# A change to a kernel

A Trainium2 kernel in raw Bass. Each change is traced through the code before it is run; then its result is given, and at the end why.

## The inputs

From the reference program:

~~~python
D_MODEL = 1024
BATCH = 1
SEQ = 512
DEPTH = 1
CHUNK = 64
EPS = 1e-6
N_BRANCH = 2
CONV_DIM = D_MODEL
CONV_WIDTH = 3
SSM_EXPAND = 2
D_SSM = SSM_EXPAND * D_MODEL
SSM_HEAD_DIM = 64
SSM_HEADS = D_SSM // SSM_HEAD_DIM
SSM_GROUPS = 8
SSM_STATE = 128
SSM_CONV_WIDTH = 4
SSM_CONV_DIM = D_SSM + 2 * SSM_GROUPS * SSM_STATE
DT_MIN = 1e-3
DT_MAX = 1e-1
D_FF = 4 * D_MODEL
N_MOD = 6
N_HEADS_A = 8
HEAD_DIM_A = 64
N_IDX_HEADS = 16
IDX_DIM = 64
TOPK_MAX = 256
N_HEADS_B = 8
QK_NOPE_DIM = 64
QK_ROPE_DIM = 32
V_DIM_B = 64
Q_LORA = 384
KV_LORA = 256
D_MIX = N_HEADS_A * HEAD_DIM_A + N_HEADS_B * V_DIM_B
D_FF_2 = 2816
ROPE_THETA = 10000.0
Q_BLOCK = 128
PROJ_SIZES = (
    N_HEADS_A * HEAD_DIM_A,
    HEAD_DIM_A,
    HEAD_DIM_A,
    N_IDX_HEADS * IDX_DIM,
    IDX_DIM,
    N_IDX_HEADS,
    Q_LORA,
    KV_LORA,
    QK_ROPE_DIM,
)
D_PROJ = sum(PROJ_SIZES)
_drawn_inputs = setup_inputs
def setup_inputs(seed=0):
    out = dict(first_inputs(seed))
    for name, value in second_inputs(seed + 1).items():
        if name != "x":
            out[name + "_2"] = value
    return out
def setup_inputs(seed=0):
    import zlib
    import numpy as np
    out = dict(_drawn_inputs(seed))
    spreads = {}
    factors = {'ssm_conv_b': 8.0,
     'd_skip': 4.972,
     'g_q_lat_2': 5.78,
     'g_kv_lat_2': 3.131,
     'g_ffn2_2': 3.033}
    for name, (base, spread) in spreads.items():
        noise = np.random.default_rng([zlib.crc32(name.encode()), seed]).standard_normal(out[name].shape)
        drawn = base * np.exp(spread * noise) if base else spread * noise
        out[name] = __import__('jax').numpy.asarray(drawn.astype(out[name].dtype))
    for name, factor in factors.items():
        out[name] = (out[name] * factor).astype(out[name].dtype)
    return out
~~~

## The kernel

This version passes the check below. Parts that the changes do not touch are left out, as marked.

~~~python
from contextlib import ExitStack, contextmanager
import numpy as np
import concourse.bass as bass
from concourse import mybir
F32 = mybir.dt.float32
F32R = mybir.dt.float32r
ALU = mybir.AluOpType
ACT = mybir.ActivationFunctionType
AX_X = mybir.AxisListType.X
P = 128
T = 512
TB = T // P
D = 1024
KB = D // P
UC = 256
UNIT = KB * UC
# ... lines 17 to 22 left out
RH = HEADS // GROUPS
# ... lines 24 to 32 left out
D_FF_2 = 2816
NH, HD = 8, 64
IDX_HEADS = 16
TOPK = 128
ROPE = 32
QH = HD + ROPE
LATB = 5
C_KA, C_QI, C_KI, C_LAT, C_KR = 512, 640, 1664, 1744, 2384
# ... lines 41 to 50 stand in the diff
STEPS = NALL + 6
B_TURN, B_FIRST, B_EVERY = 38, 40, 3
A_TURN = {46: 0, 54: 1, 62: 2}
SOFF = {1: 0, 2: 256, 3: 640}
def item(i):
    if i < NLAT:
        h, q = divmod(i, TB)
    else:
        q, h = divmod(i - NLAT, NH)
    return h, q, (q + 1) * P
class Tally:
    def __init__(self, name):
        self.name, self.base, self.per, self.i, self.local = name, 0, 0, None, 0
    def add(self, n=1):
        self.local += n
    def now(self, more=0):
        v = self.base + self.local + more
        return v + self.per * self.i if self.i is not None and self.per else v
# ... lines 69 to 76 left out
def turns(eng, n, tallies, per):
    for name in per:
        tallies[name]
    with eng.Fori(0, n) as i:
        for t in tallies.all.values():
            t.base, t.local, t.i, t.per = t.base + t.local, 0, i, per.get(t.name, 0)
        yield i
    wrong = {t.name: t.local for t in tallies.all.values() if t.local != t.per}
    assert not wrong, f"a turn moves {wrong}"
    for t in tallies.all.values():
        t.base, t.local, t.i, t.per = t.base + t.per * n, 0, None, 0
def r32(ap):
    return ap.bitcast(F32)
def build(nc, a, out):
    ctx = ExitStack()
    with ctx:
        def sem(name):
            return ctx.enter_context(nc.semaphore(name))
        def fixed(name, shape, dt=F32):
            return ctx.enter_context(nc.sbuf_tensor(name, shape, dt))
        raw = [fixed(f"raw{s}", [P, UNIT]) for s in range(2)]
        whi = [fixed(f"whi{s}", [P, UNIT], F32R) for s in range(2)]
        wlo = [fixed(f"wlo{s}", [P, UNIT], F32R) for s in range(2)]
        xT = fixed("xT", [P, KB, T])
        sq = fixed("sq", [P, 2, T])
        ss = fixed("ss", [P, T])
        rinv = fixed("rinv", [P, T])
        ident = fixed("ident", [P, P])
        triu = fixed("triu", [P, P])
        ones = fixed("ones", [P, P])
# ... lines 107 to 113 left out
        modT = fixed("modT", [P, 6, KB])
        coef = fixed("coef", [P, KB])
        epsT = fixed("epsT", [P, 1])
        dskip = fixed("dskip", [XB, 2])
        warm = fixed("warm", [P, 1])
        ln1T, ln2T = v2T[:, 0:8], v2T[:, 8:16]
        badaT, cT = v2T[:, 16:64], v2T[:, 64:72]
# ... lines 121 to 123 left out
        G = [ctx.enter_context(nc.psum_tensor(f"G{b}", [P, T], F32)) for b in range(4)]
        X = [ctx.enter_context(nc.psum_tensor(f"X{b}", [P, T], F32)) for b in range(4)]
        def phase(*specs):
            with ExitStack() as st:
                return [st.enter_context(nc.sbuf_tensor(s[0], s[1], s[2] if len(s) > 2 else F32)) for s in specs]
        split_a = (("ahi", [P, KB, T], F32R), ("alo", [P, KB, T], F32R))
        def after_a(tag, *specs):
            return phase(*((n + tag, s, d) for n, s, d in split_a), *specs)[2:]
# ... lines 132 to 137 left out
            ("sm", [P, TB, P]), ("seg", [P, RH, T]), ("bc", [P, RH, T]), ("states", [P, 3, GW]),
            ("yf", [P, 2, T]), ("yhi", [P, 2, T], F32R), ("ylo", [P, 2, T], F32R),
            ("dts", [P, 6, TB, HEADS]), ("dtw", [P, 2, HEADS]))
        ytok = xw
        acT = ss
        DT, AC, EAC, TOEND, EEND, TMP = range(6)
        (_, bhi, blo, braw0, braw1, _, qc, ccs, pb, badacc) = after_a(
            "_c", ("pacc_c", [P, KB, T]), ("bhi", [P, KB, T], F32R), ("blo", [P, KB, T], F32R), ("braw0", [P, UNIT]),
# ... lines 146 to 157 stand in the diff
            ("qaF", [P, 4, T]), ("kaF", [P, T]), ("kiF", [P, T]), ("va", [P, TB, HD]), ("wix", [P, TB, IDX_HEADS]),
            ("score", [P, 1152]), ("tab64", [P, 2, TB, HD]), ("tab32", [P, 2, TB, ROPE]), ("qtok", [P, TB, 4 * QH]),
            ("rtmp", [P, T]), ("vt", [P, TB, D // 2]), ("rl", [P, 2, T]), ("biasM", [P, T]),
            ("rtok", [P, 2, TB]), ("sm1", [P, 8]), ("nmx", [P, 16]), ("sums", [P, 16]), ("rec", [P, 16]),
            ("m8", [P, 8]))
        (lat, _, lhi, llo) = after_a("_l", ("lat", [P, TB, LATB * P]), ("lat_pad", [P, 4 * P * NH - TB * LATB * P]),
                                     ("lhi", [P, LATB, T], F32R), ("llo", [P, LATB, T], F32R))
        kk = rl[:, 0, :].rearrange("p (b n) -> p b n", b=TB)
        krt = triu[:].rearrange("p (b n) -> p b n", b=TB)
        nmask = v1
        (_, _, _, _, _, xg, r4, xout) = after_a(
            "_x", ("hhi_x", [P, KB, T], F32R), ("hlo_x", [P, KB, T], F32R), ("gs_x", [P, 2, T]), ("rr_x", [P, T]),
            ("gf_x", [P, KB]), ("xg", [P, KB, T]), ("r4", [P, TB]), ("xout", [P, TB, D]))
        pw = [sq[:, 0, :], sq[:, 1, :], ss[:], rinv[:]]
        vec_landed, x_landed = sem("vec_landed"), sem("x_landed")
        landed = [sem(f"landed{s}") for s in range(2)]
        ada_landed = [sem(f"ada_landed{s}") for s in range(2)]
        first_landed = [sem(f"first_landed{u}") for u in range(8)]
        tab_landed = sem("tab_landed")
        hi_split, lo_split = sem("hi_split"), sem("lo_split")
        tile_done = sem("tile_done")
        g_free = [sem(f"g_free{b}") for b in range(4)]
        aux_done = sem("aux_done")
        x_free = [sem(f"x_free{b}") for b in range(4)]
        gone = sem("gone")
        dve_step, act_step = sem("dve_step"), sem("act_step")
        vec_ready = sem("vec_ready")
        x_ready = sem("x_ready")
        sq_ready, ss_added, rt_ready = sem("sq_ready"), sem("ss_added"), sem("rt_ready")
        val_ready, val_hi = sem("val_ready"), sem("val_hi")
        act_ready = sem("act_ready")
        ada_acc, ada_used = sem("ada_acc"), sem("ada_used")
        dskip_ready = sem("dskip_ready")
        sg_ready, sg_used = sem("sg_ready"), sem("sg_used")
        c_ready = sem("c_ready")
        gf_ready, fx_ready = sem("gf_ready"), sem("fx_ready")
        gr_ready = sem("gr_ready")
        prep_a, prep_v = sem("prep_a"), sem("prep_v")
        acT_ready = sem("acT_ready")
        pre_ready, cv_ready, xf_ready = sem("pre_ready"), sem("cv_ready"), sem("xf_ready")
        xw_ready = sem("xw_ready")
        seg_ready, exp_ready, m_ready = sem("seg_ready"), sem("exp_ready"), sem("m_ready")
        st_ready, ytok_ready, yf_ready = sem("st_ready"), sem("ytok_ready"), sem("yf_ready")
        act_saved, bc_landed = sem("act_saved"), sem("bc_landed")
        k_ready, fm_ready = sem("k_ready"), sem("fm_ready")
        rl_ready, rl_used = sem("rl_ready"), sem("rl_used")
        lat_ready, lat_sum, lat_done = sem("lat_ready"), sem("lat_sum"), sem("lat_done")
        pool_done = sem("pool_done")
# ... lines 206 to 211 stand in the diff
        def cols(w):
            return w.rearrange("(k p) n -> p k n", p=P)
        w_in, w_conv, w_o = cols(a["w_in"][0]), cols(a["w_conv_out"][0]), cols(a["w_o"][0])
        w_ssm = a["w_ssm_out"][0].rearrange("(g b p) n -> p g b n", p=P, b=2)
        w_up, w_down = cols(a["w_up"][0]), cols(a["w_down"][0])
        w_ada = cols(a["w_ada"][0])
        ffn = [[cols(a[f"w{j}_{n}_2"][0]) for n in ("gate", "up", "down")] for j in (1, 2)]
        w_in2, w_uq, w_ukv, w_out = (cols(a[n][0]) for n in ("w_in_2", "w_uq_2", "w_ukv_2", "w_out_2"))
        def unit(t, k=KB, n=UC):
            return t[:, 0:k * n].rearrange("p (k n) -> p k n", k=k)
        block = ctx.enter_context(nc.Block())
        @block.sync
        def _(sp):
            t = Tallies()
            slot = [0]
            started = [0]
            def load(*pieces, k=KB, n=UC):
                s = slot[0]
                slot[0] ^= 1
                if started[0] >= 2:
                    sp.wait_ge(lo_split, t["n"].now(-1))
                started[0] += 1
                at = 0
                for src in pieces:
                    w = src.shape[-1]
                    dst = unit(raw[s], k, n)[:, :, at:at + w]
                    sp.dma_start(dst, src).then_inc(landed[s], 16)
                    at += w
                t["n"].add()
            def load_ada(buf, dst, unit_no):
                sp.wait_ge(ada_used, t["ada"].now(-1))
                sp.dma_start(unit(dst), w_ada[:, :, bass.ds(unit_no * UC, UC)]).then_inc(ada_landed[buf], 16)
                t["ada"].add()
# ... lines 245 to 304 left out
            def out_load(g):
                sl = slot[0]
                slot[0] ^= 1
                sp.wait_ge(lo_split, t["n"].now(-1))
# ... lines 309 to 319 left out
            with turns(sp, 2, t, {"n": 2, "ada": 2}) as i:
                for m in range(2):
                    load(w_in[:, :, bass.ds(C_GL + D + (2 * i + m) * UC, UC)])
                sp.wait_ge(tile_done, TILES_SCAN)
                for m in range(2):
                    load_ada(m, braw[m], 8 + 2 * i + m)
            with turns(sp, 2, t, {"n": 2, "ada": 2}) as i:
                load(w_in[:, :, bass.ds(C_CC + 2 * UC + i * UC, UC)])
                load(w_in[:, :, bass.ds(C_CX + 2 * UC + i * UC, UC)])
                for m in range(2):
                    load_ada(m, braw[m], 12 + 2 * i + m)
            with turns(sp, 2, t, {"n": 2, "ada": 2}) as i:
                for m in range(2):
                    load(w_in[:, :, bass.ds(C_CB + (2 * i + m) * UC, UC)])
                for m in range(2):
                    load_ada(m, braw[m], 16 + 2 * i + m)
# ... lines 336 to 348 stand in the diff
                    load(w_down[:, bass.ds(i * KB, KB), j * UC:(j + 1) * UC])
            def swiglu(w):
                gate, up, down = w
                with turns(sp, 2, t, {"n": 12}) as i:
                    for j in range(4):
                        load(gate[:, :, bass.ds(i * D + j * UC, UC)])
                        load(up[:, :, bass.ds(i * D + j * UC, UC)])
# ... lines 356 to 366 left out
            sp.wait_ge(tile_done, TILES_BEFORE_MIX2)
            sp.dma_start(tab64[:, 0], a["cos64"].rearrange("(b p) n -> p b n", p=P)).then_inc(tab_landed, 16)
            sp.dma_start(tab64[:, 1], a["sin64"].rearrange("(b p) n -> p b n", p=P)).then_inc(tab_landed, 16)
            sp.dma_start(tab32[:, 0], a["cos32"].rearrange("(b p) n -> p b n", p=P)).then_inc(tab_landed, 16)
            sp.dma_start(tab32[:, 1], a["sin32"].rearrange("(b p) n -> p b n", p=P)).then_inc(tab_landed, 16)
            sp.dma_start(nmask[:], a["nmask"]).then_inc(tab_landed, 16)
# ... lines 373 to 390 left out
        def _(pe):
            t = Tallies()
            slot = [0]
            def next_unit():
                s = slot[0]
                slot[0] ^= 1
                t["n"].add()
                pe.wait_ge(lo_split, t["n"].now())
                return s
            def take_g(b):
                used = t[f"g{b}"]
                if used.i is not None or used.now() != 0:
                    pe.wait_ge(g_free[b], used.now())
                used.add()
                return G[b]
            def take_x(b):
                used = t[f"x{b}"]
                if used.i is not None or used.now() != 0:
                    pe.wait_ge(x_free[b], used.now())
                used.add()
                return X[b]
            def fm_tile(s, m, rh, rl, k=KB, n=UC, b=None, each=None):
                bank = take_g(2 * s + m if b is None else b)
                wh, wl = unit(whi[s], k, n), unit(wlo[s], k, n)
                f = slice(m * P, (m + 1) * P)
                for j in range(k):
                    if each is not None:
                        pe.wait_ge(act_ready, each.now(j + 1))
                    pe.matmul(bank[:], wh[:, j, f], rh[:, j, :], start=(j == 0), stop=False)
# ... lines 420 to 425 stand in the diff
                    fm_tile(s, m, rh, rl, k, each=each if m == 0 else None)
            def tok_part(dst, s, b, k, n, rh, rl, width=None, each=None):
                wh, wl = unit(whi[s], k, width or n), unit(wlo[s], k, width or n)
                tk = slice(b * P, (b + 1) * P)
                for j in range(k):
                    if each is not None:
                        pe.wait_ge(act_ready, each.now(j + 1))
# ... lines 433 to 436 left out
            def tok_unit(n=UC, each=None):
                s = next_unit()
                for half in range(2):
# ... lines 440 to 443 left out
                    last.then_inc(tile_done, 1)
            def column_sum():
                t["ss"].add(KB - 1)
                bank = take_x(1)
                pe.wait_ge(ss_added, t["ss"].now())
                pe.matmul(bank[:], ones[:], ss[:], start=True, stop=True).then_inc(aux_done, 1)
            def operand(n):
                t["op"].add(n)
                pe.wait_ge(act_ready, t["op"].now())
# ... lines 453 to 464 left out
            def ada_columns(at, acc=badacc):
                b = t["ada"].local % 2
                t["ada"].add()
                pe.wait_ge(ada_acc, t["ada"].now())
                for m in range(2):
                    last = pe.matmul(X[3][:, bass.ds(at + m, 1)], acc[:, b, m * P:(m + 1) * P],
                                     ones[:, 0:1], start=True, stop=True)
                last.then_inc(ada_used, 1)
# ... lines 473 to 489 left out
            for b in range(TB):
                last = tok_part(bank[:, b * HEADS:(b + 1) * HEADS], s, b, KB, HEADS, ahi, alo,
                                each=t["op"] if b == 0 else None)
# ... lines 493 to 589 left out
            pe.wait_ge(ss_added, t["ss"].now())
            pe.matmul(bank[:], ones[:], ss[:], start=True, stop=True).then_inc(aux_done, 1)
# ... lines 592 to 597 left out
            both = {"n": 2, "g0": 1, "g1": 1, "g2": 1, "g3": 1}
# ... lines 599 to 601 left out
                    ada_columns(16 + 4 * i + 2 * m)
            for first in (24, 32):
                with turns(pe, 2, t, {**both, "ada": 2}) as i:
                    for m in range(2):
                        fm_unit(ahi, alo)
                        ada_columns(first + 4 * i + 2 * m)
            operand(KB)
            with turns(pe, 4, t, both):
# ... lines 610 to 619 stand in the diff
                for j in range(3 if last else 4):
                    fm_unit(hhi, hlo, k, each=t["op"] if j == 0 else None)
                if last:
                    s = next_unit()
                    fm_tile(s, 0, hhi, hlo, k)
                    for j in range(4):
                        turn_out(j)
                    fm_tile(s, 1, hhi, hlo, k)
                t["op"].add(k)
            def turn_out(k):
                pe.wait_ge(xg_ready, k + 1)
                for b in range(TB):
                    bank = take_x(b) if k % 4 == 0 else X[b]
# ... lines 633 to 644 stand in the diff
                s = next_unit()
                fm_tile(s, 0, ahi, alo)
                t["ss"].add(KB - 1)
                bank, bank2 = take_x(1), take_x(0) if twice else None
                pe.wait_ge(ss_added, t["ss"].now())
                pe.matmul(bank[:], ones[:], ss[:], start=True, stop=True).then_inc(aux_done, 1)
                if twice:
                    pe.matmul(bank2[:], ones[:], rr[:], start=True, stop=True).then_inc(aux_done, 1)
# ... lines 653 to 661 left out
            def tok_parts(n=UC, after=None, each=None):
                s = next_unit()
                for half in range(2):
                    bank = take_g(half)
                    for c in range(2):
                        b = 2 * half + c
                        last = tok_part(bank[:, c * UC:c * UC + n], s, b, KB, n, ahi, alo, UC, each if b == 0 else None)
                        if c:
                            last.then_inc(tile_done, 1)
# ... lines 671 to 734 left out
            def values(i):
                h, q, _ = item(i)
# ... lines 737 to 823 left out
            pe.wait_ge(ss_added, t["ss"].now())
            pe.wait_ge(xg_ready, KB)
            for b in range(TB):
                cut = slice(b * P, (b + 1) * P)
                pe.matmul(bank[:, b:b + 1], ss[:, cut], ones[:, 0:1], start=True, stop=False)
                last = pe.matmul(bank[:, b:b + 1], sq[:, 1, cut], ones[:, 0:1], start=False, stop=True)
            last.then_inc(aux_done, 1)
            turn_out(7)
        @block.scalar
# ... lines 833 to 843 stand in the diff
            def tile():
                t["tile"].add()
                act.wait_ge(tile_done, t["tile"].now())
            def aux():
                t["aux"].add()
                act.wait_ge(aux_done, t["aux"].now())
            def link(ins):
                t["step"].add()
                ins.then_inc(act_step, 1)
                act.wait_ge(act_step, t["step"].now())
            def squares():
                for k in range(KB):
                    t["x"].add()
                    act.wait_ge(x_ready, t["x"].now())
                    if k >= 2:
                        act.wait_ge(ss_added, t["ss"].now(max(1, k - 2)))
                    act.activation(sq[:, k % 2, :], xT[:, k, :], ACT.Square).then_inc(sq_ready, 1)
                t["ss"].add(KB - 1)
            def root(bank, b, width):
                act.activation(warm[:], epsT[:], ACT.Sqrt)
                aux()
                act.activation(rinv[:], bank[:], ACT.Sqrt, bias=epsT[:], scale=1.0 / width).then_inc(rt_ready, 1)
            def high(dst, src, bias=None):
                t["val"].add()
                act.wait_ge(val_ready, t["val"].now())
                if bias is None:
                    act.activation(dst, src, ACT.Copy).then_inc(val_hi, 1)
                else:
                    act.activation(dst, src, ACT.Identity, bias=bias).then_inc(val_hi, 1)
            def norm(hi=None, lo_bias=None):
                squares()
                root(X[1], 1, D)
                if hi is not None:
                    for k in range(KB):
                        high(hi[:, k, :], sq[:, k % 2, :], None if lo_bias is None else lo_bias[:, k:k + 1])
# ... lines 879 to 904 left out
            def unit(loads=1):
                s = slot[0] ^ 1
                split_next(loads)
                return s
            def conv_in(b, m, blk):
                tile()
                act.activation(cv[:, m, :], G[b][:], ACT.Identity, scale=v1T[:, 3, bass.ds(blk, 1)],
                               bias=v2T[:, bass.ds(convb0 + blk, 1)])
# ... lines 913 to 916 left out
            def scan_parts(g, conv=None):
# ... lines 918 to 924 left out
                for r in range(RH):
                    for c in range(TB):
                        last = act.activation(seg[:, r, c * P:(c + 1) * P], bc[:, r, c * P:(c + 1) * P], ACT.Relu,
                                              bias=dts[:, AC, c, bass.ds((g - 1) * RH + r, 1)], scale=-1.0)
# ... lines 929 to 988 left out
            with turns(act, GROUPS - 2, t, {"land0": 48, "land1": 32, "tile": 14, "aux": 10, "ss": 0, "val": 2,
                                            "xf": 4, "seg": 4, "bc": 16, "yf": 2, "cv": 4, "pre": 4}) as i:
# ... lines 991 to 1024 left out
            both = {"land0": 16, "land1": 16}
# ... lines 1026 to 1037 left out
            with turns(act, 2, t, {**both, "tile": 4, "val": 4}) as i:
                for u in range(2):
                    unit()
                    for m in range(2):
                        high(bhi[:, bass.ds(4 * i + 2 * u + m, 1), :], sq[:, m, :].unsqueeze(1))
                    t["tile"].add(2)
            with turns(act, 4, t, {**both, "tile": 4, "val": 2}) as i:
                s = unit()
                for m in range(2):
                    gated(ccs[:, m, :], s, m, ACT.Sigmoid)
                unit()
# ... lines 1049 to 1068 stand in the diff
                    t["x"].add()
                    act.wait_ge(x_ready, t["x"].now())
                    if twice and k == 0:
                        act.wait_ge(gf_ready, 1)
                    act.activation(ahi[:, k, :], xT[:, k, :], ACT.Identity, scale=gain[:, k:k + 1]).then_inc(val_hi, 1)
                unit()
                for k in range(KB):
                    if k >= 2:
                        act.wait_ge(ss_added, t["ss"].now(max(1, k - 2)))
                    if twice:
                        act.activation(gs[:, k % 2, :], xT[:, k, :], ACT.Square, scale=finalT[:, k:k + 1])
                    act.activation(sq[:, k % 2, :], xT[:, k, :], ACT.Square).then_inc(sq_ready, 1)
# ... lines 1081 to 1084 left out
                if twice:
# ... lines 1086 to 1088 left out
                    act.activation(rr[:], rr[:], ACT.Sqrt, bias=epsT[:]).then_inc(rt_ready, 1)
                def slab(pairs, loads_after=1, last=False, first=False):
                    for u in range(pairs):
                        if u or not first:
                            unit()
                        for m in range(2):
                            t["gr"].add()
                            act.wait_ge(gr_ready, t["gr"].now())
                            act.activation(gs[:, m, :], gs[:, m, :], ACT.Silu).then_inc(sg_ready, 1)
                        if u or not first:
                            t["tile"].add(2)
                            unit()
                        for m in range(2):
                            high(hhi[:, 2 * u + m, :], sq[:, m, :])
                        t["tile"].add(2)
                    if last:
                        act.activation(warm[:], epsT[:], ACT.Sqrt)
                    for u in range(4):
                        if not (last and u == 3):
                            unit(loads_after if u == 3 else 1)
                        t["tile"].add(2)
                        if last:
                            final_squares(2 * u)
                            final_squares(2 * u + 1)
                        if last and u == 2:
                            half_out()
# ... lines 1115 to 1236 left out
            for i in range(2 * 16, STEPS):
                attend(i)
                if i == B_TURN:
                    act.wait_ge(tile_done, t["tile"].now())
                    for k in range(4, KB):
                        b = pooled()
                        act.activation(ahi[:, k, :], X[b][:], ACT.Copy).then_inc(val_hi, 1)
# ... lines 1244 to 1255 left out
            act.activation(r4[:], G[2 * slot[0]][:, 0:TB], ACT.Sqrt, bias=epsT[:], scale=1.0 / D).then_inc(rt_ready, 1)
            aux()
            act.wait_ge(r4_ready, 1)
            for b in range(TB):
                act.activation(xout[:, b, T:D], X[b][:], ACT.Identity, scale=r4[:, b:b + 1]).then_inc(second_scaled, 1)
        @block.gpsimd
        def _(pool):
            pool.memset(ones[:], 1.0).then_inc(gone, 1)
            pool.memset(epsT[:], EPS).then_inc(gone, 1)
        @block.vector
        def _(dve):
# ... lines 1267 to 1275 stand in the diff
                    tt(wlo[s][:], raw[s][:], r32(whi[s][:]), ALU.subtract).then_inc(lo_split, 1)
                return s ^ 1
            def tile():
                t["tile"].add()
                dve.wait_ge(tile_done, t["tile"].now())
            def aux():
                t["aux"].add()
                dve.wait_ge(aux_done, t["aux"].now())
            def link(ins):
                t["step"].add()
                ins.then_inc(dve_step, 1)
                dve.wait_ge(dve_step, t["step"].now())
            def signal(ins, s, name, free=None):
                t[name].add()
                ins.then_inc(s, 1)
                if free is not None:
                    dve.wait_ge(s, t[name].now())
                    dve.sem_inc(free, 1)
            def low(dst, hi, src, bias=None):
                t["vhi"].add()
                t["op"].add()
                dve.wait_ge(val_hi, t["vhi"].now())
                if bias is None:
                    tt(dst, src, r32(hi), ALU.subtract).then_inc(act_ready, 1)
                else:
                    stt(dst, src, bias, r32(hi), ALU.add, ALU.subtract).then_inc(act_ready, 1)
# ... lines 1302 to 1317 left out
            def norm_split(hi, lo, gain, bias=None):
                add_squares()
                invert(1)
                dve.wait_ge(tile_done, t["tile"].now())
                def value(k):
                    dve.wait_ge(act_ready, t["op"].now())
                    signal(stt(sq[:, k % 2, :], xT[:, k, :], gain[:, k:k + 1], rinv[:], ALU.mult, ALU.mult),
                           val_ready, "val")
                value(0)
                for k in range(KB):
                    if k + 1 < KB:
                        value(k + 1)
                    low(lo[:, k, :], hi[:, k, :], sq[:, k % 2, :], None if bias is None else bias[:, k:k + 1])
# ... lines 1331 to 1348 left out
            def ada_unit(buf, acc):
                b = t["ada"].local % 2
                t["ada"].add()
                t[f"al{b}"].add(16)
                dve.wait_ge(ada_landed[b], t[f"al{b}"].now())
                dve.wait_ge(ada_used, t["ada"].now(-2))
                ada_sum(unit_view(buf[b]), acc[:, b, :])
# ... lines 1356 to 1410 left out
            def convs(first, blks):
                steps = []
                for m, blk in zip((first, first + 1), blks):
                    t["pre"].add()
                    seen = t["pre"].local
                    def step(j, m=m, blk=blk, seen=seen):
# ... lines 1417 to 1546 left out
            with turns(dve, GROUPS - 2, t, {"hi": 4, "tile": 14, "aux": 10, "sq": 2, "ss": 1, "rt": 1, "val": 2,
                                            "vhi": 2, "op": 2, "pre": 4, "exp": 4, "st": 1, "yt": 1, "step": 18}) as i:
# ... lines 1549 to 1612 left out
            with turns(dve, 2, t, {"hi": 2, "tile": 4, "sg": 4, "ada": 2, "al0": 16, "al1": 16, "step": 14}) as i:
# ... lines 1614 to 1622 left out
            with turns(dve, 2, t, {"hi": 2, "tile": 4, "sg": 2, "ada": 2, "al0": 16, "al1": 16, "step": 20,
                                   "used": 2}) as i:
# ... lines 1625 to 1649 left out
            dve.wait_ge(ada_used, 20)
# ... lines 1651 to 1653 left out
            with turns(dve, 4, t, {"hi": 2, "tile": 4, "sg": 2, "val": 2, "vhi": 2, "op": 2, "step": 2}) as i:
# ... lines 1655 to 1658 left out
                for m in range(2):
                    tile()
                    k = bass.ds(2 * i + m, 1)
                    link(tt(sq[:, m, :], G[2 * s + m][:], ccs[:, m, :], ALU.mult))
                    dve.sem_inc(g_free[2 * s + m], 1)
                    signal(tt(sq[:, m, :].unsqueeze(1), sq[:, m, :].unsqueeze(1), pacc[:, k, :], ALU.add),
                           val_ready, "val")
                    low(clo[:, k, :], chi[:, k, :], sq[:, m, :].unsqueeze(1))
            def residual(s, m, k, gain):
                tile()
# ... lines 1669 to 1695 stand in the diff
                    t["vhi"].add()
                    t["op"].add()
                    dve.wait_ge(val_hi, t["vhi"].now())
                    stt(alo[:, k, :], xT[:, k, :], gain[:, k:k + 1], r32(ahi[:, k, :]), ALU.mult, ALU.subtract)\
                        .then_inc(act_ready, 1)
                s0 = unit()
                for k in range(1, KB):
                    t["sq"].add(2 if k == 1 else 1)
                    dve.wait_ge(sq_ready, t["sq"].now())
                    if k > 1:
                        dve.wait_ge(ss_added, t["ss"].now())
                    if twice:
                        tt(rr[:], gs[:, 0, :] if k == 1 else rr[:], gs[:, k % 2, :], ALU.add)
                    tt(ss[:], sq[:, 0, :] if k == 1 else ss[:], sq[:, k % 2, :], ALU.add).then_inc(ss_added, 1)
# ... lines 1710 to 1712 left out
                if twice:
                    aux()
                    link(stt(rr[:], X[0][:], 1.0 / D, rinv[:], ALU.mult, ALU.mult))
                    dve.sem_inc(x_free[0], 1)
                    tt(rr[:], rr[:], rinv[:], ALU.mult).then_inc(fx_ready, 1)
                    t["rt"].add()
                    dve.wait_ge(rt_ready, t["rt"].now())
# ... lines 1720 to 1724 left out
                def slab(pairs, last=False, first=False):
# ... lines 1726 to 1940 left out
            def attend(i):
                if i < NALL:
                    _, q, w = item(i)
                    if i < NLAT:
                        scale, mask = QH ** -0.5, biasM[:, T - w:T]
                    else:
                        scale, mask = HD ** -0.5, score[:, SOFF[q]:SOFF[q] + w] if q else nmask[:]
# ... lines 1948 to 2046 left out
~~~

## The check

Each version is built for the chip and then run in the instruction-level simulator with its race detector on. The run must end, and the outputs must be finite and agree with the reference within bounds. A version can fail by a data race, a semaphore race, a deadlock, NaN or inf, wrong values, a read of memory that it has not written, or a refusal by the build. The simulator fills memory that was never written with NaN and refuses most reads of bytes that still belong to an earlier tile.

## Change 1, to the kernel above

~~~diff
--- before.py
+++ after.py
@@ -41,10 +41,12 @@
 M_VA, M_KI, M_WI, M_KR, M_W = 64, 128, 192, 208, 240
 TILES_START = KB
 TILES_SCAN = TILES_START + 1 + GROUPS * (6 + 8) + 8
+TILES_BEFORE_UP = TILES_SCAN + 8 + 16 + 16 + 8
 TILES_BEFORE_MIX2 = TILES_SCAN + 8 + 16 + 16 + 8 + 64 + 68
 VECS, VROWS = 25, 77
 FIRST_ON_PE = (0, 4)
 PAD = 12
+HALVES = (slice(0, T // 2), slice(T // 2, T))
 OPS_BEFORE_OUT = KB + 2 * GROUPS + 2 * KB
 XREADY_END = 8 + 8 + 32 + 8 + 24 + 8 + 24 + 8
 NLAT, NALL = 32, 64
@@ -146,12 +148,14 @@
             ("braw1", [P, UNIT]), ("pad_c", [P, PAD]), ("qc", [P, KB, T]), ("ccs", [P, 2, T]), ("pb", [P, 2, 2 + T]),
             ("badacc", [P, 2, UC]))
         braw = [braw0, braw1]
-        (_, _, _, clo, _, chi) = after_a(
+        (_, _, _, clo, _, chi, xwhi, xwlo) = after_a(
             "_m", ("pacc_m", [P, KB, T]), ("bhi_m", [P, KB, T], F32R), ("blo_m", [P, KB, T], F32R),
-            ("clo", [P, KB, T], F32R), ("pad_m", [P, PAD]), ("chi", [P, KB, T], F32R))
-        oraw = after_a("_o", ("oraw0", [P, UNIT]), ("oraw1", [P, UNIT]))
-        (hhi, hlo, gs, rr, gf) = after_a("_f", ("hhi", [P, KB, T], F32R), ("hlo", [P, KB, T], F32R), ("gs", [P, 2, T]),
-                                     ("rr", [P, T]), ("gf", [P, KB]))
+            ("clo", [P, KB, T], F32R), ("pad_m", [P, PAD]), ("chi", [P, KB, T], F32R),
+            ("xwhi", [P, UNIT], F32R), ("xwlo", [P, UNIT], F32R))
+        (hhi, hlo, gs, rr, gf, fraw0, fraw1, facc) = after_a(
+            "_f", ("hhi", [P, KB, T], F32R), ("hlo", [P, KB, T], F32R), ("gs", [P, 2, T]), ("rr", [P, T]),
+            ("gf", [P, KB]), ("fraw0", [P, UNIT]), ("fraw1", [P, UNIT]), ("facc", [P, 2, UC]))
+        fraw = [fraw0, fraw1]
         (kF, otok, pT, qF, qaF, kaF, kiF, va, wix, score, tab64, tab32, qtok, rtmp, vt, rl, biasM, rtok, sm1, nmx,
          sums, rec, m8) = after_a(
             "_t", ("kF", [QH, NH, T]), ("otok", [P, TB, D]), ("pT", [P, 2, T]), ("qF", [QH, NH, T]),
@@ -206,6 +210,7 @@
         lg_done, sm_ready, p_ready = sem("lg_done"), sem("sm_ready"), sem("p_ready")
         pT_ready, pv_done, o_ready = sem("pT_ready"), sem("pv_done"), sem("o_ready")
         tab_ready = sem("tab_ready")
+        xa_ready, half_done = sem("xa_ready"), sem("half_done")
         xg_ready, r4_ready = sem("xg_ready"), sem("r4_ready")
         first_scaled, second_scaled, out_done = sem("first_scaled"), sem("second_scaled"), sem("out_done")
         acum_dram = nc.dram_tensor("acum_dram", [HEADS, T], F32, kind="Internal").ap()
@@ -336,13 +341,19 @@
             with turns(sp, 4, t, {"n": 2}) as i:
                 load(w_in[:, :, bass.ds(C_GL + i * UC, UC)])
                 load(w_conv[:, :, bass.ds(i * UC, UC)])
-            with turns(sp, 2, t, {"n": 2, "ada": 2}) as i:
-                for m in range(2):
-                    load(w_o[:, :, bass.ds((2 * i + m) * UC, UC)])
-                sp.wait_ge(act_ready, OPS_BEFORE_OUT)
-                for m in range(2):
-                    load_ada(m, oraw[m], 20 + 2 * i + m)
-            with turns(sp, 4, t, {"n": 8}) as i:
+            for m in range(4):
+                load(w_o[:, :, m * UC:(m + 1) * UC])
+            for j in range(4):
+                load(w_up[:, :, j * UC:(j + 1) * UC])
+                if j == 1:
+                    sp.wait_ge(tile_done, TILES_BEFORE_UP)
+                if j:
+                    load_ada((j - 1) % 2, fraw[(j - 1) % 2], 19 + j)
+            load_ada(1, fraw[1], 23)
+            for j in range(4):
+                load(w_down[:, 0:KB, j * UC:(j + 1) * UC])
+            with turns(sp, 3, t, {"n": 8}) as n:
+                i = n + 1
                 for j in range(4):
                     load(w_up[:, :, bass.ds(i * D + j * UC, UC)])
                 for j in range(4):
@@ -420,6 +431,21 @@
                     pe.matmul(bank[:], wh[:, j, f], rl[:, j, :], start=False, stop=False)
                     last = pe.matmul(bank[:], wl[:, j, f], rh[:, j, :], start=False, stop=(j == k - 1))
                 last.then_inc(tile_done, 1)
+            def half_tile(s, m, half, wh, wl, rh, rl, each=None):
+                bank = G[2 * s + m] if half else take_g(2 * s + m)
+                f, h = slice(m * P, (m + 1) * P), HALVES[half]
+                for j in range(KB):
+                    if each is not None:
+                        pe.wait_ge(act_ready, each.now(j + 1))
+                    pe.matmul(bank[:, h], wh[:, j, f], rh[:, j, h], start=(j == 0), stop=False)
+                    pe.matmul(bank[:, h], wh[:, j, f], rl[:, j, h], start=False, stop=False)
+                    last = pe.matmul(bank[:, h], wl[:, j, f], rh[:, j, h], start=False, stop=(j == KB - 1))
+                return last
+            def half_sum(b, half):
+                t["ss"].add(4 if half else KB - 1)
+                bank = take_x(b)
+                pe.wait_ge(ss_added, t["ss"].now())
+                pe.matmul(bank[:, HALVES[half]], ones[:], ss[:, HALVES[half]], start=True, stop=True).then_inc(aux_done, 1)
             def fm_unit(rh, rl, k=KB, each=None):
                 s = next_unit()
                 for m in range(2):
@@ -610,10 +636,19 @@
                 fm_unit(ahi, alo)
                 fm_unit(bhi, blo)
             operand(KB)
-            with turns(pe, 2, t, {**both, "ada": 2}) as i:
+            for u in range(2):
+                fm_unit(chi, clo)
+            pair = []
+            for u in range(2):
+                pair.append(next_unit())
                 for m in range(2):
-                    fm_unit(chi, clo)
-                    ada_columns(40 + 4 * i + 2 * m)
+                    half_tile(pair[u], m, 0, unit(whi[pair[u]]), unit(wlo[pair[u]]), chi, clo).then_inc(half_done, 1)
+            for u in range(2):
+                for m in range(2):
+                    pe.wait_ge(xa_ready, 2 * u + m + 1)
+                    half_tile(pair[u], m, 1, unit(whi[pair[u]]), unit(wlo[pair[u]]), chi, clo).then_inc(tile_done, 1)
+                    if u == 0 and m == 0:
+                        half_sum(1, 0)
             def slab(ups, k, each=None, last=False):
                 for j in range(ups):
                     fm_unit(ahi, alo, each=each if j == 0 else None)
@@ -633,12 +668,30 @@
                     last = pe.transpose(bank[:, k % 4 * P:(k % 4 + 1) * P], xg[:, k, b * P:(b + 1) * P], ident[:])
                 if k % 4 == 3:
                     last.then_inc(aux_done, 1)
-            column_sum()
-            normed = Tally("normed")
-            normed.base = t["op"].now()
-            t["op"].add(KB)
-            with turns(pe, 4, t, {"n": 8, "g0": 4, "g1": 4, "g2": 4, "g3": 4, "op": KB}):
-                slab(4, KB, normed)
+            for half in range(2):
+                for u in range(2):
+                    if half == 0:
+                        pair[u] = next_unit()
+                    weights = (whi[pair[u]], wlo[pair[u]]) if u else (xwhi, xwlo)
+                    for m in range(2):
+                        last = half_tile(pair[u], m, half, unit(weights[0]), unit(weights[1]), ahi, alo,
+                                         t["op"] if u + m == 0 else None)
+                        if half:
+                            last.then_inc(tile_done, 1)
+                        elif u == 0 and m == 0:
+                            half_sum(0, 1)
+                t["op"].add(KB)
+            ada_columns(40, facc)
+            fm_unit(ahi, alo)
+            ada_columns(42, facc)
+            s = next_unit()
+            fm_tile(s, 0, ahi, alo)
+            ada_columns(44, facc)
+            fm_tile(s, 1, ahi, alo)
+            ada_columns(46, facc)
+            slab(0, KB)
+            with turns(pe, 3, t, {"n": 8, "g0": 4, "g1": 4, "g2": 4, "g3": 4, "op": KB}):
+                slab(4, KB)
             def swiglu(twice=False, last=False):
                 fm_unit(ahi, alo, each=t["op"])
                 t["op"].add(KB)
@@ -833,11 +886,14 @@
         def _(act):
             t = Tallies()
             slot = [0]
-            def split_next(loads=1):
+            def split_next(loads=1, aside=None):
                 s = slot[0]
                 slot[0] ^= 1
                 t[f"land{s}"].add(16 * loads)
                 act.wait_ge(landed[s], t[f"land{s}"].now())
+                if aside is not None:
+                    act.activation(aside[:], raw[s][:], ACT.Copy).then_inc(hi_split, 1)
+                    return
                 if s or t["tile"].i is not None or t["tile"].now():
                     act.wait_ge(tile_done, t["tile"].now())
                 act.activation(whi[s][:], raw[s][:], ACT.Copy).then_inc(hi_split, 1)
@@ -1049,20 +1105,62 @@
                 for m in range(2):
                     high(chi[:, bass.ds(2 * i + m, 1), :], sq[:, m, :].unsqueeze(1))
                 t["tile"].add(2)
-            with turns(act, 2, t, {**both, "tile": 4}):
-                for u in range(2):
-                    unit()
+            def square(k, h):
+                act.activation(sq[:, k % 2, h], xT[:, k, h], ACT.Square).then_inc(sq_ready, 1)
+            def half_square(k, half):
+                if half:
+                    t["x"].add()
+                    act.wait_ge(x_ready, t["x"].now())
+                else:
+                    act.wait_ge(xa_ready, k - 3)
+                act.wait_ge(ss_added, t["ss"].now(k + 2 if half and k > 5 else k - 2))
+                square(k, HALVES[half])
+            def half_root(bank, half):
+                h = HALVES[half]
+                aux()
+                act.activation(rinv[:, h], bank[:, h], ACT.Sqrt, bias=epsT[:], scale=1.0 / D).then_inc(rt_ready, 1)
+            def half_highs(half, first, n):
+                for k in range(first, first + n):
+                    high(ahi[:, k, HALVES[half]], sq[:, k % 2, HALVES[half]], modT[:, 3, k:k + 1])
+            for u in range(3):
+                unit()
+                if u < 2:
                     t["tile"].add(2)
-            norm(ahi, modT[:, 3, :])
-            with turns(act, 4, t, {"land0": 64, "land1": 64, "tile": 16, "val": 8}):
+            split_next(aside=xwhi)
+            for k in range(4):
+                t["x"].add()
+                act.wait_ge(x_ready, t["x"].now())
+                if k >= 2:
+                    act.wait_ge(ss_added, t["ss"].now(max(1, k - 2)))
+                square(k, slice(0, T))
+            act.activation(warm[:], epsT[:], ACT.Sqrt)
+            for k in range(4, KB):
+                half_square(k, 0)
+            half_root(X[1], 0)
+            half_highs(0, 0, 4)
+            for k in (4, 5):
+                half_square(k, 1)
+            half_highs(0, 4, 2)
+            for k in (6, 7):
+                half_square(k, 1)
+            half_highs(0, 6, 2)
+            t["ss"].add(KB + 3)
+            t["tile"].add(4)
+            second = unit()
+            half_root(X[0], 1)
+            half_highs(1, 0, KB)
+            def ffn_turn(first=False):
                 for u in range(4):
-                    s = unit()
+                    s = second if first and u == 0 else unit()
                     for m in range(2):
                         gated(gs[:, m, :], s, m, ACT.Relu)
                         high(hhi[:, 2 * u + m, :], sq[:, m, :])
                 for u in range(4):
                     unit()
                     t["tile"].add(2)
+            ffn_turn(True)
+            with turns(act, 3, t, {"land0": 64, "land1": 64, "tile": 16, "val": 8}):
+                ffn_turn()
             def swiglu(gain, loads_after=1, last=False, twice=False):
                 act.wait_ge(tile_done, t["tile"].now())
                 for k in range(KB):
@@ -1267,9 +1365,14 @@
             t = Tallies()
             slot = [0]
             tt, ts, stt = dve.tensor_tensor, dve.tensor_scalar, dve.scalar_tensor_tensor
-            def unit(last=False):
+            def unit(last=False, aside=None):
                 s = slot[0]
-                if not last:
+                if aside is not None:
+                    slot[0] ^= 1
+                    t["hi"].add()
+                    dve.wait_ge(hi_split, t["hi"].now())
+                    tt(aside[1][:], raw[s][:], r32(aside[0][:]), ALU.subtract).then_inc(lo_split, 1)
+                elif not last:
                     slot[0] ^= 1
                     t["hi"].add()
                     dve.wait_ge(hi_split, t["hi"].now())
@@ -1669,27 +1772,96 @@
                 dst = xT[:, k, :]
                 src = G[2 * s + m][:].unsqueeze(1)
                 signal(stt(dst, src, gain, dst, ALU.mult, ALU.add), x_ready, "x", g_free[2 * s + m])
-            with turns(dve, 2, t, {"hi": 2, "tile": 4, "x": 4, "ada": 2, "al0": 16, "al1": 16, "step": 14}) as i:
-                for u in range(2):
-                    s = unit()
-                    ada_unit(oraw, badacc)
-                    for m in range(2):
-                        residual(s, m, bass.ds(4 * i + 2 * u + m, 1), modT[:, 2, bass.ds(4 * i + 2 * u + m, 1)])
-            dve.wait_ge(ada_used, 24)
-            link(tt(modT[:, 5, :], X[3][:, 40:48], badaT[:, 40:48], ALU.add))
-            dve.sem_inc(x_free[3], 1)
-            norm_split(ahi, alo, coef, modT[:, 3, :])
-            with turns(dve, 4, t, {"hi": 8, "tile": 16, "sg": 8, "val": 8, "vhi": 8, "op": 8, "x": 8}):
+            for u in range(2):
+                s = unit()
+                for m in range(2):
+                    residual(s, m, slice(2 * u + m, 2 * u + m + 1), modT[:, 2, 2 * u + m:2 * u + m + 1])
+            def first_half(k):
+                h, s, m = HALVES[0], pair[k // 2 - 2], k % 2
+                dve.wait_ge(half_done, k - 3)
+                stt(xT[:, k, h], G[2 * s + m][:, h], modT[:, 2, k:k + 1], xT[:, k, h], ALU.mult, ALU.add).then_inc(xa_ready, 1)
+            def second_half(k):
+                h, s, m = HALVES[1], pair[k // 2 - 2], k % 2
+                tile()
+                signal(stt(xT[:, k, h], G[2 * s + m][:, h], modT[:, 2, k:k + 1], xT[:, k, h], ALU.mult, ALU.add), x_ready, "x",
+                       g_free[2 * s + m])
+            def add_square(k, h):
+                t["sq"].add(2 if k == 1 else 1)
+                dve.wait_ge(sq_ready, t["sq"].now())
+                if k > 1:
+                    dve.wait_ge(ss_added, t["ss"].now())
+                tt(ss[:, h], sq[:, 0, h] if k == 1 else ss[:, h], sq[:, k % 2, h], ALU.add).then_inc(ss_added, 1)
+                t["ss"].add()
+            def half_invert(b, half):
+                t["rt"].add()
+                dve.wait_ge(rt_ready, t["rt"].now())
+                dve.sem_inc(x_free[b], 1)
+                link(dve.reciprocal(rinv[:, HALVES[half]], rinv[:, HALVES[half]]))
+                t["aux"].add()
+            def half_value(k, half):
+                h = HALVES[half]
+                dve.wait_ge(act_ready, t["op"].now())
+                signal(stt(sq[:, k % 2, h], xT[:, k, h], coef[:, k:k + 1], rinv[:, h], ALU.mult, ALU.mult), val_ready, "val")
+            def half_low(k, half):
+                h = HALVES[half]
+                low(alo[:, k, h], ahi[:, k, h], sq[:, k % 2, h], modT[:, 3, k:k + 1])
+            pair = [unit()]
+            pair.append(pair[0] ^ 1)
+            unit(aside=(xwhi, xwlo))
+            for k in range(1, 4):
+                add_square(k, slice(0, T))
+            first_half(4)
+            first_half(5)
+            add_square(4, HALVES[0])
+            add_square(5, HALVES[0])
+            first_half(6)
+            first_half(7)
+            add_square(6, HALVES[0])
+            add_square(7, HALVES[0])
+            second_half(4)
+            half_invert(1, 0)
+            half_value(0, 0)
+            for k in range(KB):
+                if k + 1 < KB:
+                    half_value(k + 1, 0)
+                half_low(k, 0)
+                if k == 1:
+                    second_half(5)
+                if k == 4:
+                    second_half(6)
+                    add_square(4, HALVES[1])
+                if k == 5:
+                    second_half(7)
+                    add_square(5, HALVES[1])
+            add_square(6, HALVES[1])
+            add_square(7, HALVES[1])
+            second = unit()
+            half_invert(0, 1)
+            half_value(0, 1)
+            for k in range(KB):
+                if k + 1 < KB:
+                    half_value(k + 1, 1)
+                half_low(k, 1)
+            def ffn_turn(first=False):
                 for u in range(4):
-                    s = unit()
+                    s = second if first and u == 0 else unit()
+                    if first:
+                        ada_unit(fraw, facc)
                     for m in range(2):
                         gate_used(s, m)
                         signal(tt(sq[:, m, :], gs[:, m, :], gs[:, m, :], ALU.mult), val_ready, "val")
                         low(hlo[:, 2 * u + m, :], hhi[:, 2 * u + m, :], sq[:, m, :])
+                if first:
+                    dve.wait_ge(ada_used, 24)
+                    link(tt(modT[:, 5, :], X[3][:, 40:48], badaT[:, 40:48], ALU.add))
+                    dve.sem_inc(x_free[3], 1)
                 for u in range(4):
                     s = unit()
                     for m in range(2):
                         residual(s, m, slice(2 * u + m, 2 * u + m + 1), modT[:, 5, 2 * u + m:2 * u + m + 1])
+            ffn_turn(True)
+            with turns(dve, 3, t, {"hi": 8, "tile": 16, "sg": 8, "val": 8, "vhi": 8, "op": 8, "x": 8}):
+                ffn_turn()
             def swiglu(gain, last=False, twice=False):
                 dve.wait_ge(tile_done, t["tile"].now())
                 for k in range(KB):
~~~

### Trace

1. Hunks, in the diff's order.
   - Constants: `TILES_BEFORE_UP`, `HALVES`.
   - Phases: `xwhi`/`xwlo` (8 KiB each) follow `chi`. `oraw` is gone. `fraw0`, `fraw1`, `facc` follow `gf`.
   - Semaphores `xa_ready`, `half_done`.
   - SP: w_o and the first FFN turn are unrolled, ada units 20..23 move to `fraw`, and the loop has 3 turns.
   - PE: `half_tile`, `half_sum`; w_o units 2,3 and up units 0,1 run in column halves on G banks, with sums in X[1] and X[0].
   - ACT: `aside` split, half squares, roots and highs, and an unrolled `ffn_turn`.
   - DVE: the matching halves, aside low split, `ada_unit(fraw, facc)`.

2. Aliases, as offsets after ahi/alo. In `_m`, clo is 48–64 KiB, pad 48 B, chi to about 80 KiB, xwhi to about 88 KiB, xwlo to about 96 KiB. In `_f`, hhi is 0–16, hlo 16–32, gs 32–36, rr 36–38, gf 32 B, fraw0 to 46 KiB+32, fraw1 to 54 KiB+32, facc to 56 KiB+32. Does a fraw DMA hit live bytes? fraw lies over blo and clo. The first load follows `sp.wait_ge(tile_done, TILES_BEFORE_UP)`. The old sum 8+16+16+8+64+68 puts FFN's 64 after exactly that prefix, so the wait is for the last w_o tile, the last reader of clo. DVE writes facc after `ada_landed`, later still.

3. xwhi lies over `ccs` and most of `pb`; xwlo over the tail of pb and `badacc`. Can ACT's aside copy overtake DVE's read of ccs? DVE does `link(tt(... ccs ...))` and then signals `val_ready`. ACT's `high(chi...)` waits that value before reaching the aside. For badacc, `dve.wait_ge(ada_used, 20)` precedes DVE's xwlo write. The code using pb is mostly left out, but its phase precedes.

4. Space. `_t` sums to 16+16+4+16+8+2+2+1+0.25+4.5+2+1+6+2+8+4+2 = 94.75 KiB plus 288 B, or 97,312 B. `_m` sums to 98,304+48 = 98,352 B, so about 1 KiB more. The large printed fixed tensors give 48+16+4+2+2+1.5 = 73.5 KiB, ahi/alo 32, `_m` 96.05: about 201.6 KiB, plus the small printed ones and the omitted fixed lines, against about 208 usable. The total cannot be formed, but there is room of about 6 KiB for small vectors. A small risk stays.

5. Slots. Call w_o units W0..W3 at slots a,b,a,b, and up units U0 at a, U1 at b. ACT splits W1, W2, W3 in three `unit()` calls; W3 overwrites W1's whi with the tile count at 4, so W1 is finished. `split_next(aside=xwhi)` takes U0 and flips the slot. DVE: two residual calls split W1, W2; `pair=[unit()]` splits W3 and returns a; the aside takes U0; `second = unit()` splits U1 and returns a. ACT's `second` is also a. PE uses xwhi for u=0 and whi[b] for u=1. ACT splits U1 into whi[b] after `t["tile"].add(4)`, hence after all 8 w_o tiles.

6. PSUM halves. Does the second half's start harm the first? The Trainium skill on PSUM says the start flag clears has_written bits over the bank, not data; half 0's chain is already closed. For w_o, DVE reads half 0 of the same bank. PE waits `xa_ready, 2*u+m+1`, incremented by `first_half(4+2u+m)`, so read and write of one bank never overlap. For the up tiles nothing reads until the half-1 `tile_done`. `take_g` once matches one g_free per bank.

7. ss counts from S. DVE: k=1..3 give 3, half-0 k=4..7 give 7, half-1 gives 11. PE waits S+7, then S+11. ACT adds KB+3=11. ACT before overwriting sq: k=4 half 0 waits S+2 (add 2), k=6 waits S+4 (half-0 add 4), k=7 waits S+5. Half 1: k=4 waits S+2, k=5 S+3, k=6 `k+2`=8 (half-1 add 4), k=7 9. All match the last reader. Production and consumption order of `sq_ready` are both 0..3, then 4..7 low columns, then 4,5,6,7 high columns: 12 each.

8. Is there a cycle in PE, ACT and DVE? PE W2 half 1 on its first bank needs xa 1, then half_sum needs S+7, which needs first_half 4..7. Those need only `half_done` 1..4, issued before. DVE then meets second_half(4), and ACT's root gets aux. ACT highs 0..3 need values 0..3; DVE passes second_half(5) at k=1, needing the second half-1 tile, which PE issues after the sum. ACT squares 4,5 need x_ready for 4,5: already given. DVE low(4) waits high 4, which follows those squares. At k=4 and 5 DVE does second_half 6,7 and adds 4,5. ACT squares 6,7 then need x and S+8, S+9, all available; highs 6,7 release DVE k=6,7. This closes.

9. PE up: U0 m=0 half 0 waits act_ready +1..+8, then `half_sum(0, 1)` waits S+11, which DVE reaches after low(7,0) with nothing from later PE. ACT's `second = unit()` waits only w_o tiles and U1's landing. SP loads U1 after lo_split of W3. Then root on X[0], 8 more ops, and `t["op"].add(KB)` twice matches 16 lows.

10. Same-engine data. xT: first_half → xa_ready → ACT square → sq_ready → DVE, before half_value rereads it; the high half goes through x_ready likewise. rinv halves are linked. half_value(k+1) waits act_ready of low(k-1), which read the same sq columns, and low waited val_hi for ACT's read. ahi/alo low columns are written after aux, so after the earlier matmuls; high-column writes are disjoint from PE's half-0 reads.

11. Ada. SP loads 20→0, 21→1, 22→0, 23→1, waiting ada_used 19, 20, 21, 22. `local` is 0 after the last turns, so DVE and PE take b=0,1,0,1. SP loads U3 after load 21; unit 22 needs ada_columns(40), unit 23 needs ada_columns(42), which follows U2's tiles. DVE u=3 needs down0's split, whose load follows unit 23: that waits on ada_columns(42), needing DVE u=1 and g_free of u=0. No cycle. ada_columns(46) needs DVE u=3's accumulator, then DVE waits 24 after U3's tiles. modT[:,5] is linked before the residuals.

12. Turn counts. First FFN turn: 4 half-1 tiles + 2 + 2 + 8 = 16; w_o stays 8 tiles and 8 x_ready, so the absolute constants hold. SP's `i = n + 1` covers blocks 1..3 and the straight part block 0. xwhi and xwlo are written whole as F32R by ACT and DVE, before `next_unit` passes lo_split.

13. Weighing. No fault was met. The riskiest access is PE's second-half write into a w_o bank whose first half DVE reads, closed by `pe.wait_ge(xa_ready, 2 * u + m + 1)`; next is the fraw DMA over clo, closed by `TILES_BEFORE_UP`. Remaining doubt is the unseen fixed space and the omitted helpers. The forecast is a pass.

Verdict before the run: it passes the check (chance of passing: 85 in 100).

### Result

The version passed the check. It also gave the right result on a Trainium2 chip.

## Why change 1 passed

A near version failed with a data race:

~~~text
PsumBankConflict: PSUM bank conflict (core 0): DVE READ(G2) and the earlier PE WRITE(G2) both use PSUM bank 2, partitions 0-31, and nothing orders them: the earlier instruction is PE instruction #3464 and engine DVE is only synchronized with PE instructions through #3390.
Prior Instruction I-2833 :  PE Matmult out=[dt.float32@G2_set+256:[[512, 128], [1, 256]]] in=[dt.float32r@clo_set+256:[[4096, 128], [1, 256]], dt.float32r@whi1_set:[[2048, 128], [1, 128]]] start_tensor_calc=False stop_tensor_calc=False tile_size=(128, 128) tile_position=(0, 0) 
[cut]
~~~

From that version to this one:

~~~diff
--- before.py
+++ after.py
@@ -646,4 +646,5 @@
             for u in range(2):
                 for m in range(2):
+                    pe.wait_ge(xa_ready, 2 * u + m + 1)
                     half_tile(pair[u], m, 1, unit(whi[pair[u]]), unit(wlo[pair[u]]), chi, clo).then_inc(tile_done, 1)
                     if u == 0 and m == 0:
~~~

The split w_o tiles were the likeliest place to break. `first_half` has DVE read columns 0–255 of a G bank, while PE next writes columns 256–511 of that same bank. Disjoint columns do not help: the Trainium skill's PSUM page says two engines on one bank and quadrant collide whatever the address.

`half_done` orders only PE's first half before DVE's read. The reverse order comes from `pe.wait_ge(xa_ready, 2 * u + m + 1)`. `first_half(4 + 2u + m)` reads exactly the bank of tile (u, m), and its completion raises `xa_ready` to that number. `second_half` waits in `tile()`, so its read follows the second write.

The near version lacks that one wait. Its message names a PE write to `G2_set+256` with `clo_set+256` and `whi1_set`, which is a second-half w_o matmul. DVE reads G2 while synchronized with PE only through #3390, before #3464. The DVE instruction is cut; it is likely `first_half`, synchronized through `half_done`. The message reports the bank conflict, and the skill page makes the same pair a `PSUM_COLLISION` on the chip. The near version on a chip: not run. The passing version was right there.

The split up tiles need no such wait, since no printed line reads them before the second half's `tile_done`.

The trace in hindsight. The forecast was right. Step 6 decided it: it paired `xa_ready` value 2u+m+1 with `first_half(4+2u+m)` on the same bank, the very wait the near version lacks. Recounting steps 4, 7, 11 and 12 gives the same figures: 97,312 and 98,352 B, S+7 and S+11, 12 squares, `ada_used` 19 to 22, 16 tiles. Step 4's total and step 3's remark on `pb` rested on left-out lines. The successful build settles the space doubt, and the run shows no fault in the omitted helpers.

To carry over. When a tile's accumulation is split into column halves of one PSUM bank so that DVE can read the first half early, check for a wait in both directions: the read after the first half, and the second half's first matmul after that read, because the bank and quadrant count, not the columns.
